# A change to a kernel

A Trainium2 kernel in raw Bass. Each change is traced through the code before it is run; then its result is given, and at the end why.

## The inputs

From the reference program:

~~~python
D_MODEL = 1024
BATCH = 1
SEQ = 512
DEPTH = 1
ATTN_HEAD_DIM = 64
ATTN_WIDTH = D_MODEL // 2
ATTN_HEADS = ATTN_WIDTH // ATTN_HEAD_DIM
GLA_HEADS = 4
GLA_VAL_WIDTH = D_MODEL // 2
GLA_KEY_WIDTH = GLA_VAL_WIDTH // 2
GLA_DK = GLA_KEY_WIDTH // GLA_HEADS
GLA_DV = GLA_VAL_WIDTH // GLA_HEADS
GLA_GATE_RANK = 16
GLA_TAU = 16.0
GLA_CHUNK = 64
MIX_WIDTH = ATTN_WIDTH + GLA_VAL_WIDTH
IN_SPLITS = (ATTN_WIDTH, ATTN_WIDTH, ATTN_WIDTH,
             GLA_KEY_WIDTH, GLA_KEY_WIDTH, GLA_VAL_WIDTH, GLA_VAL_WIDTH, 2 * GLA_GATE_RANK)
IN_WIDTH = sum(IN_SPLITS)
DILATED_BRANCHES = ((128, 1), (512, 4), (2048, 16))
HALF_SPAN = 64
T5_BUCKETS = 32
T5_MAX_DISTANCE = 1024
NEG_INF = -1e30
N_EXPERTS = 32
TOP_K = 4
D_FF = D_MODEL
SWIGLU_LIMIT = 7.0
SWIGLU_ALPHA = 1.702
MOE_BLOCK = 128
NORM_EPS = 1e-5
kernel_name = "hybrid_dilated_attn_gla_moe_encoder"
_drawn_inputs = setup_inputs
def setup_inputs(seed: int = 0) -> dict:
    key = jax.random.key(seed)
    ks = jax.random.split(key, 20)
    f32 = jnp.float32
    nrm = lambda k, shape, s: jax.random.normal(k, shape, f32) * s
    return {
        "x": nrm(ks[0], (BATCH, SEQ, D_MODEL), 1.0),
        "norm1_g": 1.0 + nrm(ks[1], (DEPTH, D_MODEL), 0.02),
        "w_in": nrm(ks[2], (DEPTH, D_MODEL, IN_WIDTH), D_MODEL ** -0.5),
        "rel_bias": nrm(ks[3], (T5_BUCKETS, ATTN_HEADS), 0.5),
        "gla_wg_fwd": nrm(ks[4], (DEPTH, GLA_GATE_RANK, GLA_KEY_WIDTH), GLA_GATE_RANK ** -0.5),
        "gla_bg_fwd": nrm(ks[5], (DEPTH, GLA_KEY_WIDTH), 0.1),
        "gla_wg_bwd": nrm(ks[6], (DEPTH, GLA_GATE_RANK, GLA_KEY_WIDTH), GLA_GATE_RANK ** -0.5),
        "gla_bg_bwd": nrm(ks[7], (DEPTH, GLA_KEY_WIDTH), 0.1),
        "gla_norm_g": 1.0 + nrm(ks[8], (DEPTH, GLA_VAL_WIDTH), 0.02),
        "w_out": nrm(ks[9], (DEPTH, MIX_WIDTH, D_MODEL), MIX_WIDTH ** -0.5),
        "norm2_g": 1.0 + nrm(ks[10], (DEPTH, D_MODEL), 0.02),
        "router_w": nrm(ks[11], (DEPTH, D_MODEL, N_EXPERTS), D_MODEL ** -0.5),
        "router_b": nrm(ks[12], (DEPTH, N_EXPERTS), 0.01),
        "moe_w1": nrm(ks[13], (DEPTH, N_EXPERTS, D_MODEL, 2 * D_FF), D_MODEL ** -0.5),
        "moe_b1": nrm(ks[14], (DEPTH, N_EXPERTS, 2 * D_FF), 0.01),
        "moe_w2": nrm(ks[15], (DEPTH, N_EXPERTS, D_FF, D_MODEL), D_FF ** -0.5),
        "moe_b2": nrm(ks[16], (DEPTH, N_EXPERTS, D_MODEL), 0.01),
        "final_g": 1.0 + nrm(ks[17], (D_MODEL,), 0.02),
    }
def setup_inputs(seed=0):
    import zlib
    import numpy as np
    out = dict(_drawn_inputs(seed))
    spreads = {}
    factors = {'moe_b1': 8.0, 'moe_b2': 8.0, 'final_g': 2.874}
    for name, (base, spread) in spreads.items():
        noise = np.random.default_rng([zlib.crc32(name.encode()), seed]).standard_normal(out[name].shape)
        drawn = base * np.exp(spread * noise) if base else spread * noise
        out[name] = __import__('jax').numpy.asarray(drawn.astype(out[name].dtype))
    for name, factor in factors.items():
        out[name] = (out[name] * factor).astype(out[name].dtype)
    return out
~~~

## The kernel

This version passes the check below. Parts that the changes do not touch are left out, as marked.

~~~python
from contextlib import ExitStack
import numpy as np
import concourse.bass as bass
from concourse import mybir
F32 = mybir.dt.float32
I32 = mybir.dt.int32
U32 = mybir.dt.uint32
ALU = mybir.AluOpType
ACT = mybir.ActivationFunctionType
AX = mybir.AxisListType
P = 128
D, SEQ = 1024, 512
NT, NK = SEQ // P, D // P
# ... lines 14 to 22 left out
E, TOPK, FF = 32, 4, 1024
NF = FF // P
LIMIT, ALPHA = 7.0, 1.702
SLOTS = 96
GR = 32
NG = SLOTS // GR
NJ = P // GR
THR = (SEQ - 1) // SLOTS
MAXO = SEQ * TOPK // (SLOTS + 1)
# ... lines 32 to 37 left out
TW = SEQ + 3 * P
CI, CU, CO, CIO = 0, 128, 256, 384
CTH = CIO + E
CTK = CTH + THR
CJ = CTK + NT
CSN = CJ + 1
NCF = CSN + SLOTS
V1, V2, VB, VG, NV = 0, 8, 16, 20, 24
def ranks_of_slots():
    i = np.arange(SLOTS)
    return GR * (i // GR) + 8 * (i % 4) + i % GR // 4
def shape_constants():
# ... lines 50 to 55 left out
    cf[:, CTH:CTK] = SLOTS * np.arange(1, THR + 1)
    cf[:, CTK:CJ] = NJ * (P * np.arange(NT)[None, :] + p[:, None] - PAD)
# ... lines 58 to 80 left out
def pre_jobs():
# ... lines 82 to 101 left out
    for t in range(NT):
        jobs += [(("at", t, par), "v") for par in range(2)] + [(("go", t), "v")]
# ... lines 104 to 113 left out
    for t in range(NT):
        if t:
            late += [(("xT", t - 1, 0), "a"), (("xT", t - 1, 1), "v"), (("lgp", t - 1), "a"), (("lg", t - 1), "v")]
# ... lines 117 to 119 left out
        if t == NT - 1:
            late += [(("xT", t, 0), "a")]
        late += [(("wo", t, 1), "v")]
    late += [(("xT", NT - 1, 1), "v"), (("lg", NT - 1), "v"), (("rank", NT - 1), "v")]
# ... lines 124 to 127 left out
    jobs += [(("tab",), "v", 7), (("rep",), "v", order[(ring + 3) % 7])]
    return jobs
def encoder_block(nc, x, norm1_g, norm2_g, bg_f, bg_b, gla_g, w_in, rel_bias, wg_f, wg_b, w_out, router_w, router_b,
                  w1, b1, w2, b2, final_g, const_f, const_late, const_i, const_rel, out):
    ctx = ExitStack()
    def sem(name):
        return ctx.enter_context(nc.semaphore(name))
    SIZE = 53208
    RING = 40960
    mem = ctx.enter_context(nc.sbuf_tensor("mem", [P, SIZE], F32))
    def view(at, *shape, parts=P, dt=F32):
        n = int(np.prod(shape))
        assert at + n <= SIZE
        a = mem[0:parts, at:at + n]
        if dt is not F32:
            a = a.bitcast(dt)
        if len(shape) == 2:
            a = a.rearrange("p (a b) -> p a b", a=shape[0])
        if len(shape) == 3:
            a = a.rearrange("p (a b c) -> p a b c", a=shape[0], b=shape[1])
        if len(shape) == 4:
            a = a.rearrange("p (a b c d) -> p a b c d", a=shape[0], b=shape[1], c=shape[2])
        return a
    W1 = [view(16384 * q, NK, 2 * FF) for q in range(2)]
    W2 = view(32768, NF, D)
    wA, wB, wC, wD = 0, 4096, 8192, 12288
    o_nt, o_qk, o_qd, o_kd, o_ks, o_gqk = 16384, 20480, 24576, 26624, 28672, 30720
# ... lines 155 to 158 left out
    XN = view(o_qk, NT, D)
    QK = view(o_qk, NK, SEQ)
    OS = [QK[:, s, :] for s in (0, 1, 2, 4)]
    QD, KD, KS = view(o_qd, 4, 512), view(o_kd, 4, 512), view(o_ks, 4, 512)
    RELF, OH = view(o_kd, REL, parts=HA), view(o_kd + REL, REL, parts=33)
    VRW, RX = view(o_ks, P, parts=NV), view(o_ks + P, HA, parts=33)
    GQ, GK = view(o_gqk, 2, SEQ), view(o_gqk + 1024, 2, SEQ)
    KN = view(o_gqk, 4, NT, P)
    GO = view(o_gqk, NT, 512)
    MIX = view(o_ks, 2, NT, NK // 2, P)
    gA, gB = view(o_ga, 4, 512), view(o_gb, 4, 512)
    ST = view(o_ga, 4, NCH, DV)
    GV = view(o_gv, NT, 512)
    gT_, AB = view(o_gt, 4, 512), view(o_gt, 4, 512)
    WARM = view(o_gt, 512)
    AB_PARTS = AB.rearrange("p q (f d c) -> p q f d c", f=2, d=2)
# ... lines 175 to 197 stand in the diff
    HB = view(o_l, NG, 2 * FF // NJ)
    SGM = view(o_l + 1536, NG, FF // NJ)
    ACTV = view(o_l + 2304, NG, FF // NJ)
    YB = view(o_l + 2304, NG, D // NJ)
    ATT = view(o_l + 3072, NG, NF, GR)
    o_t = RING + 4096
    TB = view(o_t, 4, TW)
# ... lines 205 to 211 stand in the diff
    OH0 = [view(at + 2 * COLS * (t % NG) + 2 * E + SLOTS * (t // NG), SLOTS) for t in range(NT)]
    SEL = [view(at + 2 * COLS * g + 2 * E + 2 * SLOTS, P) for g in range(NG)]
    TAB = view(at, NG, COLS, 2)
    TABI = view(take(2 * NG * COLS), NG, COLS, 2, dt=I32)
    T96 = view(take(2 * E), 2 * E, parts=SLOTS)
    CMP = view(take(E * THR), E, THR)
    NB, BE = view(take(E), E), view(take(E), E)
    PAIR = view(take(HALF), HALF, parts=GR)
    BLK = view(take(2), 2, parts=GR)
    PN, PN2, PNE, PNL, FULL, FULL2, FIRST, SHIFT = (view(take(1), 1, parts=GR) for _ in range(8))
    REST, OF, OM, OU, UNKNOWN, USED = (view(take(2), 2, parts=GR) for _ in range(6))
    YN = view(o_t + 2048, NG, D // NJ)
    z = o_t + 2048
# ... lines 225 to 228 left out
    assert z + 544 <= o_t + 3072
    assert at <= o_t + 4 * TW + 2048, at
    at = o_t + 4 * TW + 2048
    o_av = o_t + 4 * TW
# ... lines 233 to 238 left out
    G2Q = view(o_zt, D // NJ)
    B1Q, B1T = view(o_wg, 2 * FF // NJ), view(o_zt, 2 * FF // NJ)
    B2Q, B2T = view(o_gz, D // NJ), view(o_t + 1536, D // NJ)
    CF = view(take(NCF), NCF)
# ... lines 243 to 249 left out
    mx4, den4, rden = (view(take(16), 4, NT) for _ in range(3))
    MX = view(take(NT * 8), NT, 8)
    IX = view(take(NT * 8), NT, 8, dt=U32)
    IXF = view(take(NT * TOPK), NT, TOPK)
    GT = view(take(NT * TOPK), NT, TOPK)
    g4 = view(take(NT), NT)
    RA = view(take(NT * TOPK), NT * TOPK)
    CJI = view(take(1), 1, dt=I32)
    RB = view(take(E), E)
    held = view(take(3 + NG + NT), 3 + NG + NT)
# ... lines 260 to 265 stand in the diff
    PAY, PAYI = view(o_pay, NT, TOPK, 2), view(o_pay, NT, TOPK, 2, dt=I32)
    DST = view(take(NT * TOPK), NT * TOPK, dt=I32)
    OVC = view(take(TOPK * THR), TOPK, THR)
    OV, SA, NO = (view(take(TOPK), TOPK) for _ in range(3))
    EMAP = view(take(64), 64, parts=1, dt=I32)
    CMAP = view(take(64), 64, parts=1, dt=I32)
    PAIRS = view(take(3), 3, parts=1, dt=I32)
    assert at <= o_ci + 2 * P, at
    XF = view(0, NT, D)
    FG = view(4096, D)
    JUNKF = view(5120, D)
    OHL, ROW = view(6144, NG, SEQ), view(6144 + NG * SEQ, SEQ)
    ident = CF[:, CI:CI + P]
    ones = CF[:, CO:CO + P]
    above = CF[:, CU:CU + P]
    thr = CF[:, CTH:CTH + THR].unsqueeze(1)
    banks = ctx.enter_context(nc.psum_tensor("banks", [P, 8 * 512], F32))
    bank = [banks[:, 512 * i:512 * (i + 1)] for i in range(8)]
    WIDE = banks[:, 1024:3072].rearrange("p (j n) -> p j n", j=NJ)[:, :, 0:D // NJ]
    rel_d = nc.dram_tensor("rel_d", [HA, REL], F32)
    hn_d = nc.dram_tensor("hn_d", [SEQ, D], F32)
    sum_d = nc.dram_tensor("sum_d", [SEQ * NJ, D // NJ], F32)
    tab_d = nc.dram_tensor("tab_d", [SLOTS * OV_COLS, 2], I32)
    jobs = pre_jobs()
    index = {name: j for j, (name, _, _) in enumerate(jobs)}
    emptied, before = [], []
    count, last = {"v": 0, "a": 0}, {}
    for j, (_, e, b) in enumerate(jobs):
# ... lines 294 to 299 left out
    def bank_of(name):
        return bank[jobs[index[name]][2]]
    def wait_empty(eng, *names):
        most = {}
        for n in names:
            j = index[n]
            most[jobs[j][1]] = max(most.get(jobs[j][1], 0), emptied[j])
        for e, v in most.items():
            eng.wait_ge(bank_empty[e], v)
    def wait_full(eng, name):
        eng.wait_ge(bank_full, index[name] + 1)
    s_ident, s_const, s_vec, s_oh, s_rel, s_wg = (sem(n) for n in (
# ... lines 312 to 318 stand in the diff
    ch_v, ch_a = sem("vector_chain"), sem("scalar_chain")
    s_var, s_sq, s_sd = sem("variance_ready"), sem("squares_summed"), sem("root_taken")
    s_xn = sem("x_normalized")
    s_ln, s_b, s_gd, s_ex, s_k = (sem(n) for n in (
        "gate_log_ready", "decay_sum_ready", "decay_rest_ready", "decay_exp_ready", "decayed_ready"))
    s_sig0 = sem("out_gate_sigmoid")
    s_zero = sem("score_buffer_zero")
    s_abs = sem("chunk_scores_added")
    s_os = sem("gla_out_ready")
    s_neg, s_p, s_rd, s_pn = (sem(n) for n in (
# ... lines 329 to 331 left out
    s_hx, s_hn, s_hst = sem("x_by_norm2_ready"), sem("h_ready"), [sem(f"h{t}_stored") for t in range(NT)]
    s_dt, s_exg, s_exr = sem("choices_ready"), sem("top_logits_ready"), sem("top_exp_ready")
    s_rhs, s_tabm = sem("table_operands_ready"), sem("table_tile_added")
# ... lines 335 to 337 left out
    s_w1 = [[sem(f"w1_{'ab'[q]}{k}_loaded") for k in range(NK // 2)] for q in range(2)]
# ... lines 339 to 341 left out
    s_xt = sem("xt_ready")
# ... lines 343 to 362 left out
    def _(sp):
        def load_x(t):
            sp.dma_start(X[:, t, :], x[t * P:(t + 1) * P, :]).then_inc(s_x[t], 16)
# ... lines 366 to 377 left out
        sp.dma_start(CF[:, P:NCF], const_f[:, P:NCF]).then_inc(s_const, 16)
        sp.dma_start(CIt, const_i).then_inc(s_const, 16)
        load_win("ak", OFF_AK)
        load_win("gv", OFF_GV)
        wait_full(sp, ("gqk", 3))
        load_win("av", OFF_AV)
        wait_full(sp, ("aq", 3))
        load_win("go", OFF_GO)
        wait_full(sp, ("o", NT - 1, 1))
        wout = w_out.rearrange("(k p) n -> p k n", p=P)
        for f in range(2):
# ... lines 389 to 405 stand in the diff
            sp.dma_start(G2Q[GR * j:GR * (j + 1), :], bass.AP(norm2_g.tensor, j * (D // NJ), [[0, GR], [1, D // NJ]])).then_inc(s_g2q, 16)
        for g in range(NG):
            sp.dma_start(SEL[g], const_late[:, g * P:(g + 1) * P]).then_inc(s_sel, 16)
        sp.wait_ge(s_tz, 16)
        sp.dma_start(B1Q[::GR, :], b1[0, :].rearrange("(j n) -> j n", j=NJ)).then_inc(s_b1, 16)
        sp.dma_start(B2Q[::GR, :], b2[0, :].rearrange("(j n) -> j n", j=NJ)).then_inc(s_b2, 16)
        rows = sum_d.ap().rearrange("(t p j) n -> t p (j n)", p=P, j=NJ)
        for t in range(NT):
            wait_full(sp, ("wo", t, 1))
            quarter = slice(512 * t, 512 * (t + 1))
            sp.dma_start(W1[1][:, NK - 2:NK, quarter],
                         w1[1].rearrange("(p k) n -> p k n", k=NK)[:, NK - 2:NK, quarter]).then_inc(s_w1[1][NK // 2 - 1], 16)
            if t == NT - 1:
                static_w2(0, 0)
            sp.wait_ge(s_hn, t + 1)
            sp.dma_start(hn_d[t * P:(t + 1) * P, :], HN[t % 2]).then_inc(s_hst[t], 16)
            sp.dma_start(rows[t], X[:, t, :]).then_inc(s_acc0, 16)
# ... lines 423 to 429 stand in the diff
            sp.dma_start(W1[q][:, 2 * k:2 * k + 2, :],
                         w1[bass.ds(e, 1), :, :].rearrange("e (p k) n -> (e p) k n", k=NK)[:, 2 * k:2 * k + 2, :]
                         ).then_inc(s_w1[q][k], 16)
        def load_w2(f, e):
            sp.dma_start(W2[:, 4 * f:4 * f + 4, :],
                         w2[bass.ds(e, 1), :, :].rearrange("e (p f) n -> (e p) f n", f=NF)[:, 4 * f:4 * f + 4, :]
                         ).then_inc(s_w2[f], 16)
        def reload(i, q, place):
            e1 = sp.value_load(EMAP[0:1, bass.ds(2 * i + (q + 1), 1)], min_val=0, max_val=E - 1)
            e2 = sp.value_load(EMAP[0:1, bass.ds(2 * i + (q + 2), 1)], min_val=0, max_val=E - 1)
# ... lines 440 to 457 left out
        sp.dma_start(ROW, bass.AP(const_rel.tensor, 33 * REL, [[0, P], [1, SEQ]])).then_inc(s_row, 16)
        sp.dma_start(FG, bass.AP(final_g.tensor, 0, [[0, P], [1, D]])).then_inc(s_fg, 16)
        e1 = sp.value_load(EMAP[0:1, bass.ds(2 * pairs + 1, 1)], min_val=0, max_val=E - 1)
# ... lines 461 to 471 left out
    def _(pe):
        done = [0]
        def begin(name):
# ... lines 475 to 477 left out
            return bank_of(name)
# ... lines 479 to 483 left out
        for _ in range(5):
# ... lines 485 to 619 left out
        def chunk_scores(t):
            if t == 0:
                pe.wait_ge(s_k, 12)
            to = [begin(("at", t, par)) for par in range(2)]
# ... lines 624 to 632 left out
            for par in range(2):
                full(("at", t, par), m[par])
# ... lines 635 to 670 left out
            for k in ks:
                m = pe.matmul(b[:, :], MIX[:, k // 4, t, k % 4, :], WO[:, k, n * 512:(n + 1) * 512],
                              start=k == 0, stop=k == NK - 1)
            return m
        def turned_x(t, q):
            wait_empty(pe, ("wo", t, q))
            b = begin(("xT", t, q))
            for c in range(4):
                k = 4 * q + c
                m = pe.transpose(b[:, c * P:(c + 1) * P], X[:, t, k * P:(k + 1) * P], ident)
# ... lines 681 to 693 stand in the diff
            b = begin(("rank", t))
            if t:
                pe.matmul(b[:, 0:E], ones, MSUM[t - 2] if t > 1 else MSEL[:, 0, :], start=True, stop=False)
            full(("rank", t), pe.matmul(b[:, 0:E], above, MSEL[:, t, :], start=t == 0, stop=True))
        def first_tokens(t, r):
            if t == 0 and r != 1:
                begin(("x0", r // 2))
            pe.wait_ge(s_oh0, t + 1)
            for j in range(NJ):
                m = pe.matmul(bank_of(("x0", r // 2))[GR * j:GR * (j + 1), (r % 2) * 256:(r % 2) * 256 + 256],
                              OH0[t][:, GR * r:GR * (r + 1)], X[:, t, 256 * j:256 * (j + 1)],
                              start=t == 0 and r != 1, stop=t == NT - 1, skip_group_check=True)
            return m
        tab = bank_of(("tab",))
        def table(t):
            if t == 0:
# ... lines 710 to 716 stand in the diff
        wait_empty(pe, ("pv", 0), ("pv", 1))
        wide = [begin(("wo", 0, n)) for n in range(2)]
        mixed(wide[0], 0, 0, range(0, 2))
        values(3)
        wait_empty(pe, ("pv", 2))
        mixed(wide[0], 0, 0, range(2, 3))
        for h in range(HG):
            b = begin(("gT", h))
            for t in range(NT):
                if h == 0:
# ... lines 727 to 736 left out
        for t in range(1, NT):
            b = begin(("wo", t, 0))
            if t:
# ... lines 740 to 743 left out
                wait_empty(pe, ("xT", t - 1, 0), ("xT", t - 1, 1))
# ... lines 745 to 749 left out
                full(("lg", t - 1), pe.matmul(begin(("lg", t - 1))[:, 0:E], LGT, STACK, start=True, stop=True))
# ... lines 751 to 753 left out
            if t:
# ... lines 755 to 762 left out
                table(t - 1).then_inc(s_tabm, 1)
# ... lines 764 to 767 left out
        wait_empty(pe, ("xT", u, 0))
# ... lines 769 to 772 left out
        wait_empty(pe, ("xT", u, 1))
# ... lines 774 to 785 left out
        full(("total",), pe.matmul(b[:, 0:E], ones, MSEL[:, u, :], start=False, stop=True))
        def spread():
            b = begin(("rep",))
            wait_empty(pe, ("tab",))
            pe.wait_ge(s_sel, 16 * NG)
            for g in range(NG):
                m = pe.matmul(b[:, g * 2 * E:(g + 1) * 2 * E], SEL[g][0:SLOTS, :], T96, start=True, stop=True)
            full(("rep",), m)
        def hidden(q, r, k):
            for j in range(NJ):
                m = pe.matmul(bank[r][GR * j:GR * (j + 1), :], XT[:, r, k, :],
                              W1[q][:, k, 512 * j:512 * (j + 1)], start=k == 0, stop=k == NK - 1)
# ... lines 798 to 808 left out
        def first_parts():
            pe.wait_ge(s_w1[0][0], 16)
            for r in range(NG):
# ... lines 812 to 814 left out
                if r == 1:
                    full(("tab",), table(u))
            m.then_inc(s_used, 1)
            pe.wait_ge(s_w1[0][1], 16)
            for k in range(2, 4):
                for r in range(NG):
                    m = hidden(0, r, k)
                if k == 2:
                    spread()
            m.then_inc(s_used, 1)
            assert done[0] == len(jobs)
        def expert(i, q, groups, begun=0):
            if not begun:
# ... lines 828 to 834 stand in the diff
                    m.then_inc(s_used, 1)
            pe.wait_ge(s_w1[q][NK // 2 - 1], 16 * i + (16 + 16 * (NT - 1) * q))
            for r in range(groups):
                for k in range(NK - LATE, NK):
                    m = hidden(q, r, k)
                    if r == groups - 1 and k % 2 and (groups == NG or k < NK - 1):
                        m.then_inc(s_used, 1)
                if r < NG - 1:
                    m.then_inc(s_hf, 1)
            if groups < NG:
# ... lines 845 to 873 left out
        for j in range(NJ):
            if j:
                pe.wait_ge(s_yb, 2 * NG * pairs + (NG + j))
            pe.matmul(bank[LAST[0][j]][:, 0:D // NJ], ident, XF[:, 0, j * (D // NJ):(j + 1) * (D // NJ)],
                      start=True, stop=False, skip_group_check=True)
        pe.wait_ge(s_ohl, NG - 1)
        for t in range(NT):
# ... lines 881 to 884 left out
            for r in range(NG - 1):
                if t == 0:
                    pe.wait_ge(s_yn, 2 * NG * pairs + (NG + r + 1))
                for j in range(NJ):
                    m = pe.matmul(bank[LAST[t][j]][:, 0:D // NJ], OHL[GR * j:GR * (j + 1), r, t * P:(t + 1) * P],
# ... lines 890 to 893 left out
    def _(pool):
# ... lines 895 to 907 left out
        pool.memset(MSK[:, 0, bass.ds(0, NCH, CH)], 0.0).then_inc(s_ms, 1)
        pool.memset(MSK[:, 1, bass.ds(CH - 1, NCH, CH)], 0.0).then_inc(s_ms, 1)
# ... lines 910 to 917 left out
        pool.dma_start(tab_d.ap().rearrange("(s c) v -> s (c v)", s=SLOTS), B1Q[0:SLOTS, 0:2 * OV_COLS].bitcast(I32)).then_inc(s_tz, 16)
        pool.wait_ge(s_tz, 16)
        def directions_added(t):
            wait_empty(pool, ("at", t, 0), ("at", t, 1))
# ... lines 922 to 930 left out
        last_entry = pool.to_reg(SLOTS * OV_COLS - 1)
        quarters = hn_d.ap().rearrange("t (j n) -> (t j) n", j=NJ)
        def rows_of(dst, column):
            return pool.tensor_tensor(dst, TABI[:, :, column, 0:1].rearrange("p a b c -> p (a b c)"),
                                      CJI.to_broadcast([P, NG]), ALU.add)
        def gather(column, copied):
# ... lines 937 to 939 left out
            for r in range(NG):
                pool.indirect_dma_start(out=XG[:, r, :], out_offset=None, in_=quarters,
                                        in_offset=bass.IndirectOffsetOnAxis(GI[:, r:r + 1], 0),
                                        bounds_check=last_row, oob_is_err=False).then_inc(s_gath, 16)
        def normed(t):
            for n in range(2):
                half = slice(n * 512, (n + 1) * 512)
                wait_empty(pool, ("wo", t, n))
                pool.tensor_tensor(HN[t % 2][:, half], X[:, t, half], G2[:, half], ALU.mult).then_inc(s_hx, 1)
        def overflow(t):
            pool.wait_ge(s_pay, t + 1)
            hold(NG + 1 + t)
            for a in range(TOPK):
# ... lines 953 to 959 stand in the diff
        pool.wait_ge(s_hst[0], 16)
        normed(2)
        overflow(1)
        pool.wait_ge(s_hst[1], 16)
        normed(3)
        overflow(2)
        pool.memset(TABI[:, :, COLS - 1, :], 0).then_inc(s_idx, 1)
        pool.wait_ge(s_hst[2], 16)
        pool.wait_ge(s_hst[3], 16)
# ... lines 969 to 972 left out
        pool.wait_ge(s_ov, 16 * NT * TOPK)
# ... lines 974 to 981 left out
        with pool.Fori(0, 2 * pairs + 1) as g:
            column = pool.value_load(CMAP[0:1, bass.ds(g, 1)], min_val=0, max_val=COLS - 1)
            pool.tensor_copy(GTC, TAB[:, :, bass.ds(column, 1), 1:2].rearrange("p a b c -> p (a b c)")).then_inc(s_gc, 1)
            rows_of(SI, bass.ds(column, 1)).then_inc(s_si, 1)
            column = pool.value_load(CMAP[0:1, bass.ds(g + 2, 1)], min_val=0, max_val=COLS - 1)
            pool.wait_ge(s_xt, NG * g + 2 * NG)
            gather(bass.ds(column, 1), g + 3)
            pool.wait_ge(s_si, g + 1)
            for r in range(NG):
                pool.wait_ge(s_yn, NG * g + r + 1)
                hold(r)
                pool.indirect_dma_start(out=sum_d.ap(), out_offset=bass.IndirectOffsetOnAxis(SI[:, r:r + 1], 0),
# ... lines 994 to 996 left out
        column = pool.value_load(CMAP[0:1, bass.ds(2 * pairs + 1, 1)], min_val=0, max_val=COLS - 1)
        pool.tensor_copy(GTC, TAB[:, :, bass.ds(column, 1), 1:2].rearrange("p a b c -> p (a b c)")).then_inc(s_gc, 1)
        pool.tensor_copy(VL, TABI[:, :, bass.ds(column, 1), 0:1].rearrange("p a b c -> p (a b c)")).then_inc(s_vl, 1)
# ... lines 1000 to 1004 left out
    def _(act):
        def emptied_by(ins):
            ins.then_inc(bank_empty["a"], 1)
        def plain(name, dst, scale=1.0):
            wait_full(act, name)
            emptied_by(act.activation(dst, bank_of(name)[:, :], ACT.Copy, scale=scale))
        def by_tiles(name, k, scale=1.0):
            wait_full(act, name)
            emptied_by(act.activation(MIX[:, k // 4, :, k % 4, :], bank_of(name)[:, :].rearrange("p (t b) -> p t b", t=NT), ACT.Copy,
                                      scale=scale))
        def mean_root(t, done):
            act.wait_ge(s_sq, done)
            act.activation(st4[:, t:t + 1], st4[:, t:t + 1], ACT.Sqrt, bias=EPSt, scale=1.0 / D).then_inc(s_sd, 1)
# ... lines 1018 to 1021 left out
        for src, at_row in ((norm1_g, V1), (norm2_g, V2), (bg_f, VB), (bg_b, VB + 2), (gla_g, VG)):
# ... lines 1023 to 1025 left out
        def squared_x(t):
            act.wait_ge(s_x[t], 16)
            act.activation(JUNK, X[:, t, :], ACT.Square, accum_out=st4[:, t:t + 1]).then_inc(s_sq, 1)
            mean_root(t, t + 1)
        def turned_n(t):
            wait_empty(act, ("vec",))
            wait_full(act, ("nT", t, 1))
            for c in range(4):
                k = 4 + c
                ins = act.activation(NTt[:, k, t * P:(t + 1) * P], bank_of(("nT", t, 1))[:, c * P:(c + 1) * P], ACT.Copy,
                                     scale=VT[:, V1 + k:V1 + k + 1])
            emptied_by(ins)
# ... lines 1038 to 1041 left out
        emptied_by(act.activation(RELF[:, 512:1024], bank_of(("rel", 1))[0:HA, :], ACT.Copy))
        wait_empty(act, ("rel", 0), ("rel", 1))
        act.dma_start(rel_d.ap(), RELF).then_inc(s_relst, 16)
# ... lines 1045 to 1052 left out
        def bias_rows(h):
            act.dma_start(TB[:, h % 4, :], bass.AP(rel_d, h * REL, [[1, P], [1, TW]])).then_inc(s_tb[h % 4], 16)
        act.wait_ge(s_sq, NT)
        act.wait_ge(s_relst, 16)
# ... lines 1057 to 1068 left out
        def decays(i):
# ... lines 1070 to 1075 left out
            act.activation(EG[:, i, :], gB[:, i, bass.ds(first, NCH, CH)], ACT.Exp, scale=1.0 / TAU).then_inc(s_ex, 1)
# ... lines 1077 to 1097 left out
        for i in range(4):
            wait_full(act, ("kst", i))
            emptied_by(act.activation(KN[:, i, :, :], bank_of(("kst", i))[:, :].rearrange("p (a b) -> p a b", b=P), ACT.Copy))
# ... lines 1101 to 1118 left out
        for t in range(NT):
            wait_full(act, ("go", t))
            act.activation(GO[:, t, :], bank_of(("go", t))[:, :], ACT.Sigmoid).then_inc(s_sig0, 1)
# ... lines 1122 to 1124 left out
            for par in range(2):
                wait_full(act, ("o", t, par))
                emptied_by(act.activation(OS[t].rearrange("p (f q e) -> p q f e", f=2, q=2)[:, par, :, :],
                                          bank_of(("o", t, par))[:, 0:256].rearrange("p (f e) -> p f e", f=2), ACT.Copy))
# ... lines 1129 to 1131 left out
        root(1, st16)
        by_tiles(("pv", 2), 2)
        turned(7, (0, 2))
        by_tiles(("pv", 3), 3)
        for h in range(HG):
            by_tiles(("gT", h), 4 + h, VT[:, VG + h:VG + h + 1])
        def squares(t, n):
            wait_empty(act, ("wo", t, n))
            act.wait_ge(s_sq, NT + 2 * t + n)
            act.activation(JUNK2, X[:, t, n * 512:(n + 1) * 512], ACT.Square,
# ... lines 1142 to 1148 stand in the diff
            act.activation(GT[:, t, :], GT[:, t, :], ACT.Exp, accum_out=g4[:, t:t + 1]).then_inc(s_exr, 1)
        for t in range(NT):
            if t:
                turned_x(t - 1)
                wait_full(act, ("lgp", t - 1))
                emptied_by(act.activation(LGT, bank_of(("lgp", t - 1))[:, 0:P], ACT.Copy))
            squares(t, 0)
            if t:
                top_exp(t - 1)
            if t == NT - 1:
# ... lines 1159 to 1162 left out
            act.wait_ge(s_hx, 2 * t + 2)
# ... lines 1164 to 1171 left out
        with act.Fori(0, 2 * pairs + 2) as g:
            following = act.value_load(EMAP[0:1, bass.ds(g + 1, 1)], min_val=0, max_val=E - 1)
            act.wait_ge(s_b1p, g + 1)
            act.dma_start(B1Q[::GR, :], b1[bass.ds(following, 1), :].rearrange("e (j n) -> (e j) n", j=NJ)).then_inc(s_b1, 16)
            act.wait_ge(s_b2p, g + 1)
            act.dma_start(B2Q[::GR, :], b2[bass.ds(following, 1), :].rearrange("e (j n) -> (e j) n", j=NJ)).then_inc(s_b2, 16)
# ... lines 1178 to 1193 left out
    def _(v):
        chain = [0]
        def link(ins):
            chain[0] += 1
            ins.then_inc(ch_v, 1)
            v.wait_ge(ch_v, chain[0])
        def emptied_by(ins):
            ins.then_inc(bank_empty["v"], 1)
        def chunks(a):
            return a.rearrange("p (n c) -> p n c", c=CH)
        def bcast(a, n):
            return a.unsqueeze(len(a.shape)).to_broadcast([*a.shape, n])
        def normalized(t):
            v.wait_ge(s_sd, t + 1)
            link(v.reciprocal(st4[:, t:t + 1], st4[:, t:t + 1]))
            v.tensor_scalar(XN[:, t, :], X[:, t, :], st4[:, t:t + 1], None, ALU.mult).then_inc(s_xn, 1)
        def turned_n(t, q):
            wait_full(v, ("nT", t, q))
            emptied_by(v.tensor_tensor(NTt[:, 4 * q:4 * q + 4, t * P:(t + 1) * P],
                                       bank_of(("nT", t, q))[:, :].rearrange("p (a b) -> p a b", b=P),
                                       bcast(VT[:, V1 + 4 * q:V1 + 4 * q + 4], P), ALU.mult))
# ... lines 1215 to 1217 left out
        emptied_by(v.tensor_copy(VT, bank_of(("vec",))[:, 0:NV]))
# ... lines 1219 to 1223 left out
        emptied_by(v.tensor_copy(RELF[:, 0:512], bank_of(("rel", 0))[0:HA, :]))
# ... lines 1225 to 1229 left out
        emptied_by(v.tensor_copy(ZT, bank_of(("gz",))[:, :]))
        for i in range(4):
            wait_full(v, ("gate", i))
            emptied_by(v.tensor_scalar(gA[:, i, :], bank_of(("gate", i))[:, :], VT[:, VB + i:VB + i + 1], None, ALU.add))
        def decay_sums(i):
            v.wait_ge(s_ln, i + 1)
            link(v.scalar_tensor_tensor(gA[:, i, :], gA[:, i, :], 0.0, gT_[:, i, :], ALU.min, ALU.subtract))
# ... lines 1237 to 1240 left out
            v.tensor_tensor(chunks(KS[:, i, :]), bcast(gB[:, i, bass.ds(first, NCH, CH)], CH), chunks(gB[:, i, :]),
# ... lines 1242 to 1257 left out
        def logits(i, t):
            for h in (2 * i, 2 * i + 1):
# ... lines 1260 to 1262 left out
                emptied_by(v.tensor_tensor_reduce(
                    out=LP[h][:, t, :], in0=bank_of(("s", h, t))[:, :],
# ... lines 1265 to 1276 left out
        def states(i):
# ... lines 1278 to 1282 left out
            for q, n in enumerate(order):
                add = bank_of(("ds", i, n % 2))[:, (n // 2) * DV:(n // 2 + 1) * DV]
# ... lines 1285 to 1287 left out
                else:
                    ins = v.scalar_tensor_tensor(ST[:, i, to, :], ST[:, i, n, :], EG[:, i, n:n + 1], add,
                                                 ALU.mult, ALU.add)
                if q < NCH - 3:
                    link(ins)
                else:
                    emptied_by(ins)
                    wait_empty(v, ("ds", i, n % 2))
        def turned(h, *kbs):
            for kb in kbs:
                wait_full(v, ("pt", h, kb))
                emptied_by(v.tensor_copy(PT[h][:, kb, :], bank_of(("pt", h, kb))[:, :]))
# ... lines 1300 to 1327 left out
        def masked(t):
            for par in range(2):
                wait_full(v, ("at", t, par))
                if t >= 2:
                    v.wait_ge(s_abs, t - 1)
                for fc in range(2):
                    ins = v.copy_predicated(
                        AB[:, 2 * (t % 2) + par, fc * 256:(fc + 1) * 256].rearrange("p (d c) -> p d c", d=2), mask,
                        bank_of(("at", t, par))[:, fc * 256:(fc + 1) * 256].rearrange("p (d c) -> p d c", d=2))
                    if fc == 0:
                        link(ins)
                emptied_by(ins)
        def gla_squares(t):
            wait_empty(v, ("o", t, 1))
            link(v.tensor_tensor(SQT, OS[t], OS[t], ALU.mult))
            link(v.tensor_reduce(st16[:, t, :], SQT.rearrange("p (h e) -> p h e", h=HG), AX.X, ALU.add))
        v.wait_ge(s_zero, 1)
        v.wait_ge(s_const, 32)
        for t in range(NT):
# ... lines 1347 to 1350 left out
            emptied_by(v.tensor_tensor(GO[:, t, :], GO[:, t, :], bank_of(("go", t))[:, :], ALU.mult))
# ... lines 1352 to 1354 left out
        def gated(t):
            o3 = OS[t].rearrange("p (h e) -> p h e", h=HG)
            link(v.tensor_tensor(o3, o3, bcast(st16[:, t, :], DV), ALU.mult))
            v.tensor_tensor(OS[t], OS[t], GO[:, t, :], ALU.mult).then_inc(s_os, 1)
        normalize(3, NT - 1)
        turned(4, 1, 3)
        gla_squares(NT - 1)
        v.tensor_scalar(st16, st16, 1.0 / DV, EPS, ALU.mult, ALU.add).then_inc(s_var, 1)
        turned(5, 1, 3)
        wait_empty(v, ("go", NT - 1))
        turned(6, 1, 3)
        v.wait_ge(s_sd, NT + 1)
        link(v.reciprocal(st16, st16))
        gated(0)
        gated(1)
# ... lines 1370 to 1376 stand in the diff
        after_slots = CF[:, CSN:CSN + SLOTS].unsqueeze(1).to_broadcast([P, TOPK, SLOTS])
        v.tensor_copy(EMAP[:, 0:4], CF[0:1, CIO:CIO + 4]).then_inc(ch_v, 1)
        v.tensor_copy(CMAP[:, 0:4], CF[0:1, CIO:CIO + 4]).then_inc(ch_v, 1)
        v.tensor_copy(CJI, CF[:, CJ:CJ + 1]).then_inc(ch_v, 1)
        chain[0] += 3
        def added(t, n):
            wait_full(v, ("wo", t, n))
            emptied_by(v.tensor_tensor(X[:, t, n * 512:(n + 1) * 512], bank_of(("wo", t, n))[:, :],
                                       X[:, t, n * 512:(n + 1) * 512], ALU.add))
        def variance(t):
            v.wait_ge(s_sq, NT + 2 * t + 2)
            v.tensor_scalar(st4[:, t:t + 1], ssq[:, t, 0:1], ssq[:, t, 1:2], 1.0 / D, ALU.add, ALU.mult).then_inc(s_var, 1)
        def inverse(t):
            v.wait_ge(s_sd, NT + 2 + t)
# ... lines 1391 to 1397 stand in the diff
            emptied_by(v.scalar_tensor_tensor(LG, bank_of(("lg", t))[:, 0:E], st4[:, t:t + 1], RB,
                                              ALU.mult, ALU.add))
            wait_empty(v, ("lg", t))
# ... lines 1401 to 1430 stand in the diff
            rank = RA[:, TOPK * t:TOPK * (t + 1)]
            v.tensor_copy(PAYI[:, t, :, 0], CF[:, CTK + t:CTK + t + 1].to_broadcast([P, TOPK])).then_inc(ch_v, 1)
            v.tensor_copy(PAY[:, t, :, 1], GT[:, t, :]).then_inc(ch_v, 1)
            chain[0] += 2
            link(v.tensor_tensor(OVC, bcast(rank, THR), thr.to_broadcast([P, TOPK, THR]), ALU.is_ge))
            link(v.tensor_reduce(OV, OVC, AX.X, ALU.add))
            link(v.scalar_tensor_tensor(SA, rank, float(OV_COLS), IXF[:, t, :], ALU.mult, ALU.add))
            link(v.scalar_tensor_tensor(SA, OV, float(E - SLOTS * OV_COLS), SA, ALU.mult, ALU.add))
            link(v.tensor_scalar(NO, OV, 0.0, 1.0e6, ALU.is_equal, ALU.mult))
            v.scalar_tensor_tensor(DST[:, TOPK * t:TOPK * (t + 1)], SA, -float(E), NO, ALU.add, ALU.add).then_inc(s_pay, 1)
# ... lines 1441 to 1453 left out
                inverse(t)
        u = NT - 1
        turned_x(u)
        inverse(u)
        top4(u)
        first_slots(u)
        slotted(u)
        def token_turned(r):
            v.transpose(XT[:, r, :, :], XG[:, r, :].rearrange("p (i k) -> p k i", k=NK)).then_inc(s_xt, 1)
        def tokens_turned():
            for r in range(NG):
                token_turned(r)
        v.wait_ge(s_g2q, 16 * NJ)
        wait_full(v, ("x0", 0))
        emptied_by(v.tensor_tensor(XG[:, 0:2, :], bank_of(("x0", 0))[:, :].rearrange("p (r n) -> p r n", r=2),
                                   G2Q.unsqueeze(1).to_broadcast([P, 2, D // NJ]), ALU.mult))
        wait_empty(v, ("x0", 0))
        token_turned(0)
        token_turned(1)
        wait_full(v, ("x0", 1))
        emptied_by(v.tensor_tensor(XG[:, 2, :], bank_of(("x0", 1))[:, 0:D // NJ], G2Q, ALU.mult))
        wait_empty(v, ("x0", 1))
        token_turned(2)
        weighted(u)
        v.wait_ge(s_hst[NT - 2], 16)
        wait_full(v, ("total",))
        v.tensor_scalar(MANY, bank_of(("total",))[0:GR, 4:E], float(2 * GR), None, ALU.is_gt).then_inc(ch_v, 1)
        chain[0] += 1
        emptied_by(v.tensor_tensor(CMP, bcast(bank_of(("total",))[:, 0:E], THR), thr.to_broadcast([P, E, THR]), ALU.is_gt))
# ... lines 1483 to 1487 left out
        def wide(a, n):
            return a.unsqueeze(1).to_broadcast([GR, 2, n])
# ... lines 1490 to 1492 left out
        linked(v.tensor_reduce(NB, CMP, AX.X, ALU.add),
# ... lines 1494 to 1497 left out
        linked(v.tensor_scalar(PAIR, CF[0:GR, CIO:CIO + HALF], 2.0, BE[0:GR, E - 1:E], ALU.mult, ALU.is_lt))
        linked(v.tensor_reduce(PN, PAIR, AX.X, ALU.add))
        v.tensor_scalar(PAIRS[:, N_FULL:N_FULL + 1], FULL[0:1, :], PN[0:1, 0:1], 2.0, ALU.add, ALU.add).then_inc(s_emap, 1)
        wait_full(v, ("tab",))
        emptied_by(v.tensor_copy(T96, bank_of(("tab",))[0:SLOTS, 0:2 * E]))
        linked(v.tensor_scalar(BLK[:, 0:1], CF[0:GR, CTK:CTK + 1], 1.0 / NJ, float(PAD - 4), ALU.mult, ALU.add),
               v.tensor_scalar(BLK[:, 1:2], CF[0:GR, CTK:CTK + 1], 1.0 / NJ, float(PAD - 4 + GR), ALU.mult, ALU.add),
               v.tensor_scalar(PNE, PN, float(E // 2 - 1), None, ALU.add),
               v.tensor_scalar(PNL, PN, float(E // 2 - 3), None, ALU.add),
               v.scalar_tensor_tensor(FEW, CF[0:GR, CIO:CIO + n_rest], some, NTH, ALU.add, ALU.subtract))
# ... lines 1508 to 1512 left out
        rows = bank_of(("rep",))[:, 0:NG * 2 * E].rearrange("p (g e v) -> p g e v", g=NG, v=2)
        v.tensor_copy(TABI[:, :, 0:E, 0], rows[:, :, :, 0]).then_inc(s_tabr, 1)
        emptied_by(v.tensor_copy(TAB[:, :, 0:E, 1], rows[:, :, :, 1]))
        overflowing(u)
        linked(v.tensor_scalar(FULL2, FULL, 2.0, None, ALU.mult),
# ... lines 1518 to 1520 left out
               v.tensor_tensor(OVE, wide(BE[0:GR, :], E), BLK.unsqueeze(2).to_broadcast([GR, 2, E]), ALU.is_le))
        linked(v.tensor_tensor(DIF, DIF, MANY, ALU.mult),
               v.tensor_reduce(OF, OVE, AX.X, ALU.add))
# ... lines 1524 to 1526 left out
        linked(v.tensor_scalar(REST, BLK, PN2, None, ALU.subtract),
# ... lines 1528 to 1530 left out
               v.tensor_reduce(OM, OVE, AX.X, ALU.add))
# ... lines 1532 to 1536 left out
        linked(v.tensor_tensor(WHO, wide(ORD, n_rest), REST.unsqueeze(2).to_broadcast([GR, 2, n_rest]), ALU.is_equal),
               v.scalar_tensor_tensor(OM, OM, float(E), OU, ALU.add, ALU.add),
               v.tensor_tensor(OF, OF, USED, ALU.mult))
        linked(v.tensor_tensor(WHO, WHO, wide(CF[0:GR, CIO + 4:CIO + E], n_rest), ALU.mult),
               v.tensor_scalar(OM, OM, float(COLS - 1), float(1 - COLS), ALU.min, ALU.add))
        linked(v.tensor_reduce(REST, WHO, AX.X, ALU.add), v.tensor_tensor(OM, OM, USED, ALU.mult))
# ... lines 1543 to 1615 left out
        def total(t):
            v.wait_ge(s_yl[t], 16)
            v.wait_ge(s_add, t + 1)
            if t == NT - 1:
                whole = XF[:, t, :].rearrange("p (j n) -> p j n", j=NJ)
                ins = v.tensor_tensor(whole, whole, WIDE, ALU.add)
            else:
                for j in range(NJ):
                    part = XF[:, t, j * (D // NJ):(j + 1) * (D // NJ)]
                    ins = v.tensor_tensor(part, part, bank[LAST[t][j]][:, 0:D // NJ], ALU.add)
# ... lines 1626 to 1634 left out
def kernel(**inputs):
# ... lines 1636 to 1639 left out
    arrays = {
        "x": a["x"].reshape(SEQ, D), "norm1_g": a["norm1_g"].reshape(NK, P), "norm2_g": a["norm2_g"].reshape(NK, P),
        "bg_f": a["gla_bg_fwd"].reshape(2, P), "bg_b": a["gla_bg_bwd"].reshape(2, P),
        "gla_g": a["gla_norm_g"].reshape(4, P), "w_in": a["w_in"].reshape(D, IN_W), "rel_bias": a["rel_bias"],
        "wg_f": a["gla_wg_fwd"].reshape(RANK, 256), "wg_b": a["gla_wg_bwd"].reshape(RANK, 256),
        "w_out": a["w_out"].reshape(D, D), "router_w": a["router_w"].reshape(D, E),
        "router_b": a["router_b"].reshape(1, E), "w1": a["moe_w1"].reshape(E, D, 2 * FF),
        "b1": a["moe_b1"].reshape(E, 2 * FF), "w2": a["moe_w2"].reshape(E, FF, D), "b2": a["moe_b2"].reshape(E, D),
        "final_g": a["final_g"].reshape(1, D), "const_f": cf, "const_late": cl, "const_i": ci, "const_rel": oh,
# ... lines 1649 to 1652 left out
    args.append(nc.dram_tensor("out_y", (SEQ, D), F32, kind="ExternalOutput").ap())
    encoder_block(nc, *args)
    r = run_bass_kernel_spmd(nc, [{f"in_{n}": v for n, v in arrays.items()}], core_ids=[0])
    return r.results[0]["out_y"].reshape(1, SEQ, D)
~~~

## The check

Each version is built for the chip and then run in the instruction-level simulator with its race detector on. The run must end, and the outputs must be finite and agree with the reference within bounds. A version can fail by a data race, a semaphore race, a deadlock, NaN or inf, wrong values, a read of memory that it has not written, or a refusal by the build. The simulator fills memory that was never written with NaN and refuses most reads of bytes that still belong to an earlier tile.

## Change 1, to the kernel above

~~~diff
--- before.py
+++ after.py
@@ -175,23 +175,21 @@
     WO = view(32768, NK, D)
     LP = [view((wC, wD, wA, wC)[h // 2] + 2048 * (h % 2), NT, SEQ) for h in range(HA)]
     PT = [view((wA, wC, wD, wA)[h // 2] + 2048 * (h % 2), NT, SEQ) for h in range(HA)]
-    at = o_qd
+    at = o_kd
     def take(n):
         nonlocal at
         at += n
         return at - n
     RWs = view(take(NK * E), NK, E)
-    G2 = view(take(D), D)
-    RHS = [view(take(2 * TOPK * E), TOPK, E, 2) for _ in range(2)]
-    ONS = [view(take(TOPK * SLOTS), TOPK, SLOTS) for _ in range(2)]
-    OHT = [view(take(TOPK * E), TOPK, E) for _ in range(2)]
+    RHS = view(take(2 * TOPK * E), TOPK, E, 2)
+    ONS = view(take(TOPK * SLOTS), TOPK, SLOTS)
+    OHT = view(take(TOPK * E), TOPK, E)
     LG = view(take(E), E)
     OHV = view(take(TOPK * E), TOPK, E)
     MSEL = view(take(NT * E), NT, E)
     MSUM = [view(take(E), E) for _ in range(2)]
     JUNK2 = view(take(512), 512)
-    FST, RK = view(take(TOPK), TOPK), view(take(1), 1)
-    STACK, LGT = view(take(E), E), view(take(P), P)
+    STACK = view(take(E), E)
     assert at <= o_ks, at
     X = view(RING, NT, D)
     o_l = RING
@@ -205,7 +203,7 @@
     JUNK = view(o_t, D)
     ABS = [view(o_t + 512 * q, 2, 2, P) for q in range(2)]
     HN = [view(o_t + 2048 + D * q, D) for q in range(2)]
-    HT = [view(o_t + NK * P * q, NK, P) for q in range(2)]
+    HT, G2 = view(o_t, NK, P), view(o_t + NK * P, D)
     XG = view(o_t, NG, D // NJ)
     XT = view(o_t + 768, NG, NK, GR)
     at = o_t + 4096
@@ -260,6 +258,7 @@
     GI, SI = (view(take(NG), NG, dt=I32) for _ in range(2))
     GTC, VL = view(take(NG), NG), view(take(NG), NG)
     EPSt, DUM = view(take(1), 1), view(take(4), 4)
+    LGT, FST, RK = view(take(P), P), view(take(TOPK), TOPK), view(take(1), 1)
     assert at <= SIZE, at
     at = o_ci
     o_pay = take(NT * TOPK * 2)
@@ -312,7 +311,7 @@
         "ident_loaded", "const_loaded", "vec_loaded", "onehot_loaded", "relbias_loaded", "gatew_loaded"))
     s_x = [sem(f"x{t}_loaded") for t in range(NT)]
     s_win = {k: sem(f"win_{k}_loaded") for k in ("gqk", "gz", "gv", "go", "aq", "ak", "av")}
-    s_relst, s_rw = sem("rel_stored"), sem("router_loaded")
+    s_relst, s_rw, s_g2 = sem("rel_stored"), sem("router_loaded"), sem("norm2_loaded")
     s_wo = [sem(f"wout_half{f}_loaded") for f in range(2)]
     s_tb = [sem(f"toeplitz{i}_loaded") for i in range(4)]
     s_ms, s_warm, s_gqk2 = sem("pool_memset"), sem("warm_operand_zero"), sem("win_gqk_second_half_loaded")
@@ -389,17 +388,20 @@
             sp.dma_start(WO[:, 4 * f:4 * f + 4, :], wout[:, 4 * f:4 * f + 4, :]).then_inc(s_wo[f], 16)
         sp.dma_start(RWs, router_w.rearrange("(k p) e -> p k e", p=P)).then_inc(s_rw, 16)
         sp.dma_start(RB, bass.AP(router_b.tensor, 0, [[0, P], [1, E]])).then_inc(s_rw, 16)
-        sp.dma_start(G2, bass.AP(norm2_g.tensor, 0, [[0, P], [1, D]])).then_inc(s_rw, 16)
         def static_w1(q, k, e):
             sp.dma_start(W1[q][:, 2 * k:2 * k + 2, :],
                          w1[e].rearrange("(p k) n -> p k n", k=NK)[:, 2 * k:2 * k + 2, :]).then_inc(s_w1[q][k], 16)
+        def static_row(k):
+            sp.dma_start(W1[1][:, k, :], w1[1].rearrange("(p k) n -> p k n", k=NK)[:, k, :]).then_inc(s_w1[1][k // 2], 16)
         def static_w2(f, e):
             sp.dma_start(W2[:, 4 * f:4 * f + 4, :],
                          w2[e].rearrange("(p f) n -> p f n", f=NF)[:, 4 * f:4 * f + 4, :]).then_inc(s_w2[f], 16)
         wait_full(sp, ("pv", NP - 1))
+        sp.dma_start(G2, bass.AP(norm2_g.tensor, 0, [[0, P], [1, D]])).then_inc(s_g2, 16)
         for k in range(NK // 2):
             static_w1(0, k, 0)
         static_w1(1, 0, 1)
+        static_row(NK - 4)
         wait_full(sp, ("gT", HG - 1))
         static_w1(1, 1, 1)
         for j in range(NJ):
@@ -423,7 +425,7 @@
         static_w2(1, 0)
         wait_full(sp, ("x0", 1))
         wait_full(sp, ("tab",))
-        static_w1(1, 2, 1)
+        static_row(NK - 3)
         sp.wait_ge(s_emap, 3)
         pairs = loaded(sp, N_PAIRS)
         def load_w1(q, k, e):
@@ -681,13 +683,13 @@
             full(("xT", t, q), m)
         def logits(b, t, ks):
             for k in ks:
-                m = pe.matmul(b[:, 0:E], HT[t % 2][:, k, :], RWs[:, k, :], start=k == 0, stop=k == NK - 1)
+                m = pe.matmul(b[:, 0:E], HT[:, k, :], RWs[:, k, :], start=k == 0, stop=k == NK - 1)
             return m
         def logit_parts(t):
             b = begin(("lgp", t))
             for k in range(NK):
                 j = k % NJ
-                m = pe.matmul(b[GR * j:GR * (j + 1), 0:P], RWs[:, k, :], HT[t % 2][:, k, :], start=k < NJ, stop=k >= NJ)
+                m = pe.matmul(b[GR * j:GR * (j + 1), 0:P], RWs[:, k, :], HT[:, k, :], start=k < NJ, stop=k >= NJ)
             full(("lgp", t), m)
         def ranks(t):
             pe.wait_ge(s_dt, t + 1)
@@ -710,7 +712,7 @@
                 begin(("tab",))
             pe.wait_ge(s_rhs, t + 1)
             for a in range(TOPK):
-                m = pe.matmul(tab[0:SLOTS, 0:2 * E], ONS[t % 2][:, a, :], RHS[t % 2][:, a, :, :],
+                m = pe.matmul(tab[0:SLOTS, 0:2 * E], ONS[:, a, :], RHS[:, a, :, :],
                               start=t == 0 and a == 0, stop=t == NT - 1 and a == TOPK - 1)
             return m
         pe.wait_ge(s_wo[0], 16)
@@ -828,7 +830,7 @@
                 pe.wait_ge(s_xt, 2 * NG * i + (NG * q + NG))
             for k in range(begun, NK - LATE):
                 if k % 2 == 0:
-                    pe.wait_ge(s_w1[q][k // 2], 16 * i + 16)
+                    pe.wait_ge(s_w1[q][k // 2], 16 * i + (32 if q == 1 and k == NK - 4 else 16))
                 for r in range(groups):
                     m = hidden(q, r, k)
                 if k % 2:
@@ -953,7 +955,7 @@
                 pool.indirect_dma_start(out=tab_d.ap(), out_offset=bass.IndirectOffsetOnAxis(DST[:, TOPK * t + a:TOPK * t + a + 1], 0),
                                         in_=PAYI[:, t, a, :], in_offset=None, bounds_check=last_entry,
                                         oob_is_err=False).then_inc(s_ov, 16)
-        pool.wait_ge(s_rw, 48)
+        pool.wait_ge(s_g2, 16)
         normed(0)
         normed(1)
         overflow(0)
@@ -1142,7 +1144,7 @@
                            accum_out=ssq[:, t, n:n + 1]).then_inc(s_sq, 1)
         def turned_x(t):
             wait_full(act, ("xT", t, 0))
-            emptied_by(act.activation(HT[t % 2][:, 0:4, :], bank_of(("xT", t, 0))[:, :].rearrange("p (a b) -> p a b", b=P),
+            emptied_by(act.activation(HT[:, 0:4, :], bank_of(("xT", t, 0))[:, :].rearrange("p (a b) -> p a b", b=P),
                                       ACT.Copy))
         def top_exp(t):
             act.wait_ge(s_exg, t + 1)
@@ -1370,7 +1372,7 @@
         turned(7, 1, 3)
         gated(2)
         gated(3)
-        v.wait_ge(s_rw, 48)
+        v.wait_ge(s_rw, 32)
         v.tensor_tensor(RWs, RWs, bcast(VT[:, V2:V2 + NK], E), ALU.mult).then_inc(s_rwg, 1)
         v.tensor_reduce(STACK, ident.rearrange("p (j e) -> p e j", j=NJ), AX.X, ALU.add).then_inc(s_rwg, 1)
         io = CF[:, CIO:CIO + E]
@@ -1391,7 +1393,7 @@
             v.reciprocal(st4[:, t:t + 1], st4[:, t:t + 1]).then_inc(s_rs, 1)
         def turned_x(t):
             wait_full(v, ("xT", t, 1))
-            emptied_by(v.tensor_copy(HT[t % 2][:, 4:8, :], bank_of(("xT", t, 1))[:, :].rearrange("p (a b) -> p a b", b=P)))
+            emptied_by(v.tensor_copy(HT[:, 4:8, :], bank_of(("xT", t, 1))[:, :].rearrange("p (a b) -> p a b", b=P)))
         def top4(t):
             wait_full(v, ("lg", t))
             v.wait_ge(s_rs, t + 1)
@@ -1401,30 +1403,30 @@
             link(v.max(MX[:, t, :], LG))
             link(v.max_index(IX[:, t, :], MX[:, t, :], LG))
             link(v.tensor_copy(IXF[:, t, :], IX[:, t, 0:TOPK]))
-            link(v.tensor_tensor(OHT[t % 2], bcast(IXF[:, t, :], E), io.unsqueeze(1).to_broadcast([P, TOPK, E]),
+            link(v.tensor_tensor(OHT, bcast(IXF[:, t, :], E), io.unsqueeze(1).to_broadcast([P, TOPK, E]),
                                  ALU.is_equal))
-            v.tensor_reduce(MSEL[:, t, :], OHT[t % 2].rearrange("p k e -> p e k"), AX.X, ALU.add).then_inc(s_dt, 1)
+            v.tensor_reduce(MSEL[:, t, :], OHT.rearrange("p k e -> p e k"), AX.X, ALU.add).then_inc(s_dt, 1)
             v.tensor_scalar(GT[:, t, :], MX[:, t, 0:TOPK], MX[:, t, 0:1], None, ALU.subtract).then_inc(s_exg, 1)
-            if t >= 2:
-                v.wait_ge(s_tabm, t - 1)
-            v.tensor_scalar(RHS[t % 2][:, :, :, 0], OHT[t % 2], CF[:, CTK + t:CTK + t + 1], None, ALU.mult)
+            if t:
+                v.wait_ge(s_tabm, t)
+            v.tensor_scalar(RHS[:, :, :, 0], OHT, CF[:, CTK + t:CTK + t + 1], None, ALU.mult)
         def first_slots(t):
             wait_full(v, ("rank", t))
             link(v.scalar_tensor_tensor(RK, bank_of(("rank", t))[:, 0:1], 1.0, MSEL[:, t, 0:1], ALU.add, ALU.mult))
             v.tensor_scalar(OH0[t], CF[:, CSN:CSN + SLOTS], RK, st4[:, t:t + 1],
                             ALU.is_equal, ALU.mult).then_inc(s_oh0, 1)
         def slotted(t):
-            emptied_by(v.tensor_tensor(OHV, OHT[t % 2],
+            emptied_by(v.tensor_tensor(OHV, OHT,
                                        bank_of(("rank", t))[:, 0:E].unsqueeze(1).to_broadcast([P, TOPK, E]), ALU.mult))
             wait_empty(v, ("rank", t))
             link(v.tensor_reduce(RA[:, TOPK * t:TOPK * (t + 1)], OHV, AX.X, ALU.add))
-            link(v.scalar_tensor_tensor(ONS[t % 2], bcast(RA[:, TOPK * t:TOPK * (t + 1)], SLOTS), 1.0, after_slots,
+            link(v.scalar_tensor_tensor(ONS, bcast(RA[:, TOPK * t:TOPK * (t + 1)], SLOTS), 1.0, after_slots,
                                         ALU.add, ALU.is_equal))
         def weighted(t):
             v.wait_ge(s_exr, t + 1)
             link(v.reciprocal(g4[:, t:t + 1], g4[:, t:t + 1]))
             link(v.tensor_scalar(GT[:, t, :], GT[:, t, :], g4[:, t:t + 1], None, ALU.mult))
-            v.tensor_tensor(RHS[t % 2][:, :, :, 1], OHT[t % 2], bcast(GT[:, t, :], E), ALU.mult).then_inc(s_rhs, 1)
+            v.tensor_tensor(RHS[:, :, :, 1], OHT, bcast(GT[:, t, :], E), ALU.mult).then_inc(s_rhs, 1)
         def overflowing(t):
             if 0 < t < NT - 1:
                 link(v.tensor_tensor(MSUM[t - 1], MSUM[0] if t > 1 else MSEL[:, 0, :], MSEL[:, t, :], ALU.add))
~~~

### Trace

1. The hunks in order.
 - Layout: `at = o_kd` instead of `o_qd`. `RHS`, `ONS`, `OHT` become single buffers. `G2`, `FST`, `RK`, `LGT` leave this block.
 - `HT` is single at `o_t`, and `G2` sits at `o_t + NK * P`.
 - `LGT`, `FST`, `RK` go to the tail.
 - New semaphore `s_g2`.
 - SP: the G2 load moves after `wait_full(sp, ("pv", NP - 1))`. `static_row(NK - 4)` is issued early and `static_row(NK - 3)` replaces `static_w1(1, 2, 1)`.
 - PE: `HT`, `ONS`, `RHS` lose their index. The wait for k = 4, q = 1 becomes `16 * i + 32`.
 - Pool waits `s_g2`. ACT and DVE use the single `HT`. DVE waits `s_rw` 32, and `s_tabm` t instead of t - 1.

2. Space in the `o_kd` block, in words: RWs 256, RHS 256, ONS 384, OHT 128, LG 32, OHV 128, MSEL 128, MSUM 64, JUNK2 512, STACK 32. The sum is 1920, and `o_ks - o_kd` is 2048. It fits. The tail grows by 128 + 4 + 1 = 133 words under `assert at <= SIZE`; some takes in it are left out, so that total cannot be formed.

3. Is row 4 of `W1[1]` free early? It covers 16384 + 4 * 2048 = 24576 to 26624, exactly the old QD area. SP has passed `wait_full(sp, ("o", NT - 1, 1))` and the pv wait. PE matmuls complete in order, so its QD reads are over, and the new block begins at 26624. No printed new view lies in row 4. The earlier RWs load into the KD area has the same `o` wait in front of it; the chunk-score matmuls precede `o`. Some readers of QD and KD are in omitted lines.

4. Row 5 covers 26624 to 28672, the whole new block. It is loaded after `x0,1` and `tab` are full. `tab` full needs `table(3)`, which needs `s_rhs` 4, so OHT, RHS and ONS have been used; the `total` matmul on MSEL is printed ahead of `first_parts` in PE order. RK now lies elsewhere. Closed for the printed readers.

5. Counts on `s_w1[1][2]`: row 4 adds 16 and row 5 adds 16, making 32. For i = 0 the wait is 32; each reload adds 16, so i = 1 waits 48 and i = pairs waits 16 * pairs + 32. The full sum is demanded, so neither DMA's partial completion can satisfy it. `s_w1[1][3]` still receives four quarters, 64 = 16 + 48. `s_rw` receives RWs and RB, 32, and DVE waits 32.

6. Single `HT`. For t = 1, ACT and DVE write it after `xT(1, q)` is full. In the job list `lgp(0)` and `lg(0)` precede `xT(1, 0)`, and PE finishes in order, so `HT`'s reads for t = 0 are over. At t = 3 the order is `lgp(2)`, `lg(2)`, then `xT(3, 0)`, `wo(3, 1)`, `xT(3, 1)`. Closed. Later `XG` overwrites `HT` after `x0` is full, which needs OH0[3] and hence `lg(3)`.

7. Single RHS, ONS, OHT. `top4(1)` waits `s_tabm` 1, from `table(0)`, which waits `s_rhs` 1. PE issues `table(t - 1)` in iteration t, before `lg(t)` in iteration t + 1, and `table(2)` precedes `lg(3)` after the loop. So `weighted(t - 1)` must already precede `top4(t)` on DVE. The waits are 1, 2, 3 and three increments exist. RHS and ONS are written after the wait; OHT is written before it, but only DVE reads OHT. No cycle appears.

8. G2 load against TB. G2 is at `o_t + 1024` to `o_t + 2048`; TB spans `o_t` to `o_t + 3584`. The last pv product depends on every head's logits, which read TB. ABS ends at `o_t + 1024`. HN starts at `o_t + 2048`. Pool waits `s_g2` 16, the full DMA count, before `normed(0)`. The load side is ordered.

9. Who overwrites G2? `XT = view(o_t + 768, NG, NK, GR)` has 3 * 8 * 32 = 768 words: `o_t + 768` to `o_t + 1536`. r = 0 ends at 1024, r = 1 writes 1024 to 1280, r = 2 writes 1280 to 1536. G2's first half is 1024 to 1536. `B2T` at `o_t + 1536` meets the second half. Formerly `HT[1]` was here, and only PE read it; G2 is read by Pool in `normed(3)`.

10. Is `normed(3)` ordered before `token_turned(1)`? Pool runs `normed(2)`, `overflow(1)`, `wait_ge(s_hst[1], 16)`, then `normed(3)`: it waits `("wo", 3, 0)` empty, reads G2[0:512] and increments `s_hx` to 7, then 8 for the second half. DVE, after adding `wo(3, 1)`, runs `turned_x(u)`, `inverse(u)`, `top4(u)`, `first_slots(u)`, `slotted(u)`, then `v.wait_ge(s_g2q, 64)`, `wait_full(v, ("x0", 0))`, the XG product, `token_turned(0)`, `token_turned(1)`.

11. The indirect paths. `s_g2q` is an SP load issued before the row stores. `x0` full needs `s_oh0` 4 from DVE and `lg(3)`. `inverse(3)` needs `s_sd` NT + 5 from ACT. ACT waits `s_hx, 2 * t + 2`: at t = 2 that is 6, covering `normed(2)` only; at t = 3 it is 8, but this guards scaling HN, which itself follows the root. Whether the root of t = 3 is issued before that wait stands in omitted lines 1159 to 1162; HN's scaling needs its result, so before is the natural reading. `s_exr` 4 is awaited in `weighted(u)`, after `token_turned(2)`, and `v.wait_ge(s_hst[NT - 2], 16)` is also after it and covers only tile 2. ACT's last bank emptying, `xT(3, 0)`, precedes `wo(3, 1)` in the job order and does not show `s_hx` 7.

12. Consequence: Pool's first-half read for tile 3 and DVE's writes of XT r = 1, 2 touch the same bytes with no printed wait between them. Pool also has four indirect DMAs and the wait for HN[1]'s store ahead of that read, so lateness is possible. Engines run independently and only semaphores order them, as the Trainium skill's architecture overview states.

13. Weighing: spaces, DMA counts and the single buffers close. The unclosed access is the G2 read of `normed(3)` against the XT transposes. It would be met as an unordered write after read before any wrong value is compared. The remaining doubt is an ordering wait in the omitted ACT or PE lines. The forecast is a data race.

Verdict before the run: it fails with a data race (chance of passing: 35 in 100).

### Result

The version failed with a data race.

~~~text
RaceCondition: Single-core race (core 0)
WRITE(mem) without proper synchronization with prior op READ(mem) which is Pool instruction #48, but this WRITE is only synchronized with Pool instructions through #42.
Prior Instruction I-3156 :  PL TensorTensor wait:S[bank_empty_v]>=91 out=[dt.float32@mem_set+48128:[[53208, 128], [1, 512]]] in=[dt.float32@mem_set+44032:[[53208, 128], [1, 512]], dt.float32@mem_set+46080:[[53208, 128], [1, 512]]] op=AluOpType.mult  update:S[x_by_norm2_ready]++1
Current Instruction I-4446 : DVE StreamTranspose out=[dt.float32@mem_set+46080:[[53208, 128], [1, 256]]] in=[dt.float32@mem_set+45312:[[53208, 128], [1, 8], [8, 32]]]  update:S[xt_ready]++1
~~~

## Trying a fix

Steps 9 to 12 found it: I-3156 is `normed(3)` reading the first half of `G2` at 46080, and I-4446 is `token_turned(1)` writing `XT` there. DVE must wait for Pool's eighth `s_hx` increment, which also covers the second half, before that transpose.

~~~diff
--- before.py
+++ after.py
@@ -1472,4 +1472,5 @@
         wait_empty(v, ("x0", 0))
         token_turned(0)
+        v.wait_ge(s_hx, 2 * NT)
         token_turned(1)
         wait_full(v, ("x0", 1))
~~~

Both halves of `normed(3)` precede count 8, so the writes of `XT` for r = 1 and 2 and the later `B2T` follow every read of `G2`. The new risk is a deadlock: Pool needs both `wo(3, n)` banks emptied, `s_hst[1]` and `s_pay` 2, all likely due from earlier DVE work. No space or count changes. A second race in left-out lines remains possible, but the printed single buffers and DMA counts close. Chance of passing: 84 in 100.

The patched version passed the check.

The patched version passed in the simulator; it was not run on a chip. That bears out the wait as a cure for the race on `G2`. It holds `token_turned(1)` and what follows on DVE until Pool has done both halves of `normed(3)`, and gives up that overlap; `XT` alone needs count 7. The writer of `B2T` is left out: the forecast's words on "the later `B2T`", and its deadlock argument, marked likely, lean on left-out lines, and only the run in the simulator supports them.

## Why change 1 failed

The deciding rule is in the Trainium skill's architecture overview: engines run in parallel and only semaphores order them. In the passing kernel `G2` lay in the `o_qd` block. The bytes it took were `HT[1]`, whose last PE readers are the matmuls of `lg(3)`, and DVE waits until `lg(3)` is full. A chip could overwrite `G2` before Pool reads it and spoil `HN` for tile 3. How often it would do so was not measured.

The trace in hindsight. The forecast was right. Steps 9, 10 and 12 decided it, and they hold. The recount agrees: the block is 1920 of 2048 words, the `s_w1[1][2]` wait starts at 32, and `s_hx` is 7 and 8 for tile 3. Step 11 rested on left-out ACT lines; the message settles that doubt, since no such path ordered DVE after the Pool read. Steps 2, 3 and 4 also leaned on left-out lines for the tail total and for other readers; change 1 and the patched version both got past `assert at <= SIZE`, which settles the total, and on the other readers the patched version, which differs by one wait, supports steps 3 and 4 in the simulator only.

To carry over. When a buffer moves into bytes that another engine's buffer used, list every later writer of those bytes and find the semaphore, or the chain of them, that carries the new buffer's last read to it when the writer is on another engine; waits that covered the old buffer's PE reader need not cover a Pool reader.
